# A change to a kernel

A Trainium2 kernel in raw Bass. Each change is traced through the code before it is run; then its result is given, and at the end why.

## The inputs

From the reference program:

~~~python
D_MODEL = 1024
BATCH = 1
SEQ = 512
DEPTH = 1
HEAD_DIM = 64
DIL_GROUPS = ((128, 1), (512, 4), (2048, 16))
DIL_HEADS_PER_GROUP = 4
N_DIL_HEADS = DIL_HEADS_PER_GROUP * len(DIL_GROUPS)
N_SB_HEADS = 8
DIL_WIDTH = N_DIL_HEADS * HEAD_DIM
DIL_OUT_WIDTH = DIL_HEADS_PER_GROUP * HEAD_DIM
SB_WIDTH = N_SB_HEADS * HEAD_DIM
D_FF = 4 * D_MODEL
BLOCK = 128
RMS_EPS = 1e-6
NEG_INF = -1e30
IN_COLS = 3 * DIL_WIDTH + 3 * SB_WIDTH + 2 * D_MODEL
SPLITS = (DIL_WIDTH, 2 * DIL_WIDTH, 3 * DIL_WIDTH,
          3 * DIL_WIDTH + SB_WIDTH, 3 * DIL_WIDTH + 2 * SB_WIDTH, 3 * DIL_WIDTH + 3 * SB_WIDTH,
          3 * DIL_WIDTH + 3 * SB_WIDTH + D_MODEL)
CHUNK = 64
N_META = 16
EPS = 1e-6
POOL_WIDTH = 512
POOL_GROUPS = 4
POOL_GROUP_DIM = POOL_WIDTH // POOL_GROUPS
POOL_WINDOWS = (2, 4, 8, 16)
GLA_HEADS = 4
GLA_DK = 64
GLA_DV = 128
GLA_KEY = GLA_HEADS * GLA_DK
GLA_VAL = GLA_HEADS * GLA_DV
GLA_GATE_RANK = 16
GLA_TAU = 16.0
D_FF_2 = 4 * D_MODEL
def setup_inputs(seed=0):
    out = dict(first_inputs(seed))
    for name, value in second_inputs(seed + 1).items():
        if name != "x":
            out[name + "_2"] = value
    return out
def setup_inputs(seed=0):
    import zlib
    import numpy as np
    out = dict(_drawn_inputs(seed))
    spreads = {}
    factors = {'norm_mix_g': 4.122,
     'b_gate': 8.0,
     'b_gate_2': 3.797,
     'gla_norm_2': 4.107,
     'norm_mlp_g': 4.287}
    for name, (base, spread) in spreads.items():
        noise = np.random.default_rng([zlib.crc32(name.encode()), seed]).standard_normal(out[name].shape)
        drawn = base * np.exp(spread * noise) if base else spread * noise
        out[name] = __import__('jax').numpy.asarray(drawn.astype(out[name].dtype))
    for name, factor in factors.items():
        out[name] = (out[name] * factor).astype(out[name].dtype)
    return out
~~~

## The kernel

This version passes the check below. Parts that the changes do not touch are left out, as marked.

~~~python
from contextlib import ExitStack
import concourse.bass as bass
from concourse import mybir
F32 = mybir.dt.float32
F32R = mybir.dt.float32r
I32 = mybir.dt.int32
BF16 = mybir.dt.bfloat16
U32 = mybir.dt.uint32
ALU = mybir.AluOpType
ACT = mybir.ActivationFunctionType
AX_X = mybir.AxisListType.X
P = 128
DM = 1024
KT = DM // P
S1 = 512
META = 16
S2 = META + S1
ONE, ALL, REAL = 1, 2, 3
HALF2 = S2 // 2
DH = 64
# ... lines 21 to 25 left out
HB = 256
# ... lines 27 to 31 left out
CH, NCH = 64, 9
# ... lines 33 to 36 left out
LEVELS = (64, 32, 16, 8, 4, 2)
# ... lines 38 to 40 left out
T_QKV_A, T_GATE_A, T_QKV_B, T_GATE_B, T_UP_A, T_UP_B, T_OUT, T_MLP = 0, 18, 26, 38, 46, 54, 62, 70
# ... lines 42 to 55 left out
def make_loads():
    loads, t = [], 0
    def add(name, at, kt, slabs):
        nonlocal t
        loads.append((name, at, kt, slabs, t))
# ... lines 61 to 65 left out
    def rows(name, base):
# ... lines 67 to 69 left out
    rows("w_in_rows", 14 * P)
    wide("w_in", 3 * DIL_W + 3 * SB_W, 8)
    wide("w_in", 3 * DIL_W, 8)
    rows("w_in_rows", 3 * DIL_W + 8 * P)
# ... lines 74 to 141 left out
def build(nc, d):
# ... lines 143 to 148 left out
    def weight_view(name, at, kt, cols):
        if name == "pool_mix":
            return d["w_pool_mix_2"][0].rearrange("g c e -> c g e")
        if name in ("mlp_out", "mlp_out_2"):
            c, i = at
            w = d["w_mlp_out" if name == "mlp_out" else "w_ff2_2"][0]
            return w[c * DM:(c + 1) * DM, i * 256:(i + 1) * 256].rearrange("(k p) n -> p k n", p=P)
        if name == "w_in_rows":
            i, col = at
# ... lines 158 to 161 left out
        return w[:, at:at + cols].rearrange("(k p) n -> p k n", p=P)
    ctx = ExitStack()
    with ctx:
# ... lines 165 to 173 left out
        F = sb("F", [P, 2, S2])
        SQ = sb("SQ", [P, 2, META + S2])
        SS, RS = sb("SS", [P, S2]), sb("RS", [P, S2])
        RS1 = SS[:, 0:S1]
        ident, ones = sb("ident", [P, P]), sb("ones", [P, P], F32R)
# ... lines 179 to 201 left out
        ps = ctx.enter_context(nc.psum_tensor("ps", [P, 8, 512], F32))
        def region(at, *shape):
# ... lines 204 to 206 left out
            assert at + n <= AR, (at, shape)
            v = arena[:, at:at + n]
# ... lines 209 to 223 left out
        Sg = [F[:, :, :].rearrange("p a b -> p (a b)"), SQ[:, :, :].rearrange("p a b -> p (a b)")]
        Vs = [SQ[:, :, :].rearrange("p a b -> p (a b)")[:, 0:DM].rearrange("p (c x) -> p c x", c=4),
              F[:, :, :].rearrange("p a b -> p (a b)")[:, 0:DM].rearrange("p (c x) -> p c x", c=4)]
        PTb = [region(13072, 2, 512), region(14096, 2, 512)]
# ... lines 228 to 297 left out
        sb_scores, sb_rest, sb_take, sb_scan, sb_probs = (
            sem("sb_scores"), sem("sb_rest"), sem("sb_take"), sem("sb_scan"), sem("sb_probs"))
        newest_ready = sem("newest_ready")
        qk_hi, qk_lo = sem("qk_hi"), sem("qk_lo")
        sb_pt_psum, sb_pt_copied, sb_pv = sem("sb_pt_psum"), sem("sb_pt_copied"), sem("sb_pv")
# ... lines 303 to 341 left out
        def parity_rows(r):
            return slice(CH - CH * r, 2 * CH - CH * r)
# ... lines 344 to 368 left out
        def sums_split(norm):
            buf = (BB if norm in (0, 3) else AA)[:, :, :, :].rearrange("p a k n -> p (a k n)")
            at = 0 if norm == 0 else 4 * 7 * HB
            return buf[:, at:at + S1], buf[:, at + S1:at + 2 * S1]
# ... lines 373 to 427 left out
            return ps[:, 2 + a // 2, a % 2 * 256:a % 2 * 256 + 256] if value_start(t) == T_V_A else ps[:, 4 + a, :]
        def value_blocks(w, t):
            return w[:, t % 2, :].rearrange("p (k n) -> p k n", k=4 if value_start(t) == T_V_A else 2)
        def raw_slab(t):
            p, half, kt, n = slab[t]
            if value_start(t) is not None:
                return raw[:, p % 2, half * DM:(half + 1) * DM].rearrange("p (k n) -> p k n", k=KT)
            return raw_half(p % 2, half, kt, n)
        def lr_slab(col):
            return w_slab(wh, T2_LR % 2, KT)[:, :, col:col + 16]
        def first_raw(q):
            return raw[:, 0, q * S1:(q + 1) * S1].rearrange("p (k t n) -> p t k n", k=2, t=2)
        def first_weights(w, q):
            return w[:, :, q * 256:(q + 1) * 256].rearrange("p t (k n) -> p t k n", k=2)
        def w_slab(w, slot, kt):
            return w[:, slot, 0:kt * P].rearrange("p (k n) -> p k n", k=kt)
        def by_block(ap):
            return ap.rearrange("p (n c r) -> p n r c", n=4, c=4)
        def by_class(ap):
            return ap.rearrange("p (c i) -> p i c", c=4)
        def oa_bank(k):
            return 7 - k % 2
        def oT_view(k):
            return ps[:, oa_bank(k), 0:2 * P].rearrange("p (a c r) -> p a c r", a=2, c=4)
        def oa_view(t, n):
            return t[:, 0:2, n * P:(n + 1) * P].rearrange("p a (r c) -> p a c r", c=4)
        def dil_unit(u):
            n, jp = 3 - u // 2, u % 2
            nb, w = 1 if n == 0 else 2, 32 * (n + 1)
            return n, jp, nb, w, nb * P
        def qk_high(i):
            return (Bh if i < 4 else Bl)[:, 2 + i % 4, 0:S1]
        def qk_plain(i):
            return qb[:, i, :] if i < 4 else kb[:, i - 4, :]
        def sb_unit(w):
            n, hp = 3 - w // 4, w % 4
# ... lines 464 to 469 stand in the diff
            return 7 - n % 2
        def level_ref(y):
            l, j = y // 2, y % 2
            c0 = 1 if l < len(LEVELS) else 0
            b = LEVELS[l] if l < len(LEVELS) else CH
            at = b // 2 - 1 if l < len(LEVELS) else CH - 1
            v = bS[:, j, c0 * CH:(c0 + 8) * CH].rearrange("p (a b) -> p a b", b=b)
            return v, v[:, :, at:at + 1].to_broadcast([P, S1 // b, b]), b
        U_DIAG, U_END, U_START = 2 * len(LEVELS), 2 * len(LEVELS) + 2, 2 * len(LEVELS) + 4
        def exp_no(y):
            return y if y < U_DIAG else y - 2
        NORMED, HIDDEN = {ONE: (Bh, Bl), REAL: (Ah, Al)}, {ONE: (Ah, Al), REAL: (Bh, Bl)}
        MLPS = {ONE: (T_MLP, N_HID, first_mlp), REAL: (T2_MLP, N2_HID, second_mlp)}
        block = ctx.enter_context(nc.Block())
        @block.sync
        def _(sp):
            def load_x(i):
                at = slice(i * 256, (i + 1) * 256)
                sp.dma_start(xnat[:, :, at], d["x"][0].rearrange("(a p) d -> p a d", p=P)[:, :, at])\
                  .then_inc(x_in[i], 16)
            def params():
                row = 0
                for name, n in (("norm_mlp_g", 8), ("norm_final_g", 8), ("norm_mix_2", 8),
                                ("norm_ffn_2", 8), ("norm_final_2", 8), ("b_gate", 16), ("b_gate_2", 2),
                                ("pool_scale_2", 4), ("gla_norm_2", 4)):
                    v = d[name] if len(d[name].shape) == 1 else d[name][0]
                    sp.dma_start(vrow[row:row + n, :], v.rearrange("(a b) -> a b", b=P)).then_inc(params_in, 16)
                    row += n
                sp.dma_start(mnat[0:META, :], d["meta_tokens_2"]).then_inc(params_in, 16)
                for i in range(2):
                    sp.dma_start(wgu[16 * i:16 * i + 16, :], d["w_gate_up_2"][0]).then_inc(params_in, 16)
            def load(p):
                name, at, kt, n, t = loads[p]
                if p >= 2:
                    sp.wait_ge(lo_ready, loads[p - 2][4] + loads[p - 2][3])
                view = weight_view(name, at, kt, n * P)
# ... lines 506 to 563 left out
        def _(pool):
# ... lines 565 to 570 left out
            after(pool.memset(ident[:, :], 0.0))
            pool.memset(ones[:, :].bitcast(F32), 1.0).then_inc(consts_ready, 1)
            pool.affine_select(out=ident[:, :], in_=ident[:, :], compare_op=ALU.not_equal, fill=1.0, base=0,
# ... lines 574 to 583 left out
            for c in range(4):
                rows = slice(32 * c, 32 * c + 32)
                pool.iota(DI0[rows, :], pattern=[[-1, 256]], base=P + c, channel_multiplier=4).then_inc(di_ready, 1)
                pool.wait_ge(di_ready, 2 * c + 1)
                pool.iota(DI4[rows, :], pattern=[[-1, 128]], base=96, channel_multiplier=1).then_inc(di_ready, 1)
# ... lines 589 to 644 left out
            def s13_sums(which, c, q):
# ... lines 646 to 648 left out
                rows, cols = w[c * DM:(c + 1) * DM, :], slice(q * 256, (q + 1) * 256)
                right = slice(q * 256 + P, (q + 1) * 256)
# ... lines 651 to 655 left out
                for o, s in ((0, S3), (1, S1_)):
                    at = slice(q * 256 + o * P, q * 256 + o * P + P)
                    pool.dma_start(blk(sums[:, s]), rows[0:S1, at].rearrange("(k p) n -> p k n", p=P))                        .then_inc(s13_base, 16)
                pool.wait_ge(s13_base, 32 * u + 32)
                for kappa, s in ((0, S3), (1, S1_)):
                    pool.dma_start(blk(sums[:, s]), rows[kappa * S1:(kappa + 1) * S1, right]
# ... lines 662 to 730 left out
        def _(act):
            act.dma_start(grow[0:KT, :], d["norm_mix_g"][0].rearrange("(a b) -> a b", b=P)).then_inc(gain_in, 16)
            def convert(t):
# ... lines 734 to 740 left out
                if t == T2_LR:
                    act.activation(lr_slab(0), raw_slab(t)[:, :, 0:16], ACT.Copy).then_inc(hi_ready, 1)
                else:
                    act.activation(w_slab(wh, t % 2, kt), raw_slab(t), ACT.Copy).then_inc(hi_ready, 1)
            def split(n, dst, src):
                act.wait_ge(f_ready, staged(n))
                act.activation(dst, src, ACT.Copy).then_inc(hi_split, 1)
# ... lines 748 to 753 left out
            def feed(norm, n, m, col, kind, dst=None, ready=None):
# ... lines 755 to 758 left out
                act.activation((Ah if dst is None else dst)[:, m, 0:width(kind)], X[:, m, S2 - width(kind):S2],
                               ACT.Copy, scale=vecT[:, col + m:col + m + 1]).then_inc(hi_split, 1)
                if m < KT - 1:
                    square(norm, m, kind)
            def stats(norm):
                act.wait_ge(consts_ready, 3)
                act.wait_ge(stat_done, norm + 1)
                act.activation(RS[:, 0:S1], ps[:, 7, :], ACT.Sqrt, bias=epsb[:, 0:1], scale=1.0 / DM)\
                   .then_inc(sqrt_ready, 1)
            def gate(t, g, col=None):
                act.wait_ge(evac_done, t + 1)
                act.activation(g, g, ACT.Tanh, bias=halfb[:, col:col + 1] if col is not None else 0.0,
                               scale=0.5).then_inc(gate_done, 1)
            def strassen_chunk(which, c):
# ... lines 773 to 776 left out
                def slab_weights(j):
# ... lines 778 to 780 left out
                    act.activation(w_slab(wh, j % 2, KT), raw_half((p0 + i) % 2, j % 2, KT, 2), ACT.Copy)\
                       .then_inc(hi_ready, 1)
                def upper_left(q):
                    act.wait_ge(w_landed[(p0 + 4 + q) % 2], landed_count(p0, 4 + q) + 64 * c)
                    act.activation(blk(Sh[:, 0:S1]), quarter(p0 + 4 + q, 0, 0), ACT.Copy).then_inc(a11_hi, 1)
                def first_sums(q):
                    act.wait_ge(s13_sum[q % 2], 16 * pairs + 32 * (q // 2) + 32)
                    act.activation(Sh[:, S1:3 * S1], first_and_third(q), ACT.Copy).then_inc(s13_hi, 1)
                def second_sum(q):
                    act.wait_ge(s2_sum, pairs + q + 1)
                    act.activation(wh[:, 0, S1:DM], sums[:, S2_], ACT.Copy).then_inc(s2_hi, 1)
                def fourth_sum(q):
                    act.wait_ge(s4_sum, pairs + q + 1)
                    act.activation(wh[:, 0, 0:S1], sums[:, S4], ACT.Copy).then_inc(s4_hi, 1)
                def last_sums(q):
                    act.wait_ge(s4_sum, pairs + q + 1)
                    act.activation(wh[:, 0, :], sums[:, S4:S2_ + 1].rearrange("p s n -> p (s n)"), ACT.Copy)\
                       .then_inc(s4_hi, 1)
                def lower(q):
                    act.activation(lower_slot(wh), lower_pair(p0 + 4 + q), ACT.Copy).then_inc(hi_ready, 2)
                for j in range(8):
# ... lines 802 to 814 left out
                    if j < 4:
                        act.activation(hidden_part(Hh, k, B11, 2), first_half(k)[:, 0:2].rearrange("p b n -> p (b n)"),
                                       ACT.Copy).then_inc(hid_hi, 1)
                    else:
                        act.activation(hidden_part(Hh, k, T2_, 2), second_half[:, 0:2].rearrange("p b n -> p (b n)"),
                                       ACT.Copy).then_inc(hid_hi, 1)
# ... lines 821 to 823 left out
                        act.activation(hidden_part(Hh, k, T4, 3), second_half[:, 2:5].rearrange("p b n -> p (b n)"),
                                       ACT.Copy).then_inc(hid_hi, 1)
# ... lines 826 to 830 left out
                for q in range(4):
# ... lines 832 to 841 left out
                    else:
                        act.wait_ge(blk_done, done + 5)
                        act.wait_ge(w_landed[p0 % 2], landed_count(p0, 8) + 64 * c)
                        act.activation(w_slab(wh, 0, KT), raw_half(p0 % 2, 0, KT, 2), ACT.Copy).then_inc(hi_ready, 1)
                        act.wait_ge(slab_done, t + 16)
                        act.activation(w_slab(wh, 1, KT), raw_half(p0 % 2, 1, KT, 2), ACT.Copy).then_inc(hi_ready, 1)
            def mlp_last():
                t0, n0, w = T_MLP + 16 * (CHUNKS - 1), N_HID, width(ONE)
                for j in range(16):
# ... lines 851 to 855 left out
                    else:
# ... lines 857 to 866 left out
                        act.activation(SQ2[:, m % 2, :], x, ACT.Square, scale=vecT[:, G_FIN + m:G_FIN + m + 1])\
                           .then_inc(sq2_ready, 1)
                        act.activation(Bh[:, m, META:S2], x, ACT.Copy, scale=gain2[:, m:m + 1])\
                           .then_inc(hi_split, 1)
                        if m == 0:
                            act.activation(Bh[:, :, 0:META], meta2, ACT.Copy).then_inc(meta_hi, 1)
                    if j == 7:
                        convert(t + 2)
                for i, (sums_done, n, sq) in enumerate(((ss_done, 16, SS[:, 0:S1]), (ss2_done, 8, SS2[:, META:S2]))):
                    act.wait_ge(sums_done, n)
                    act.activation(first_sums_hi[:, i], sq, ACT.Copy).then_inc(first_hi, 1)
# ... lines 878 to 885 left out
            def block_high(hi, src, i):
                act.activation(two(hi, i), src, ACT.Copy).then_inc(tw_hi, 1)
            def mlp_tokens():
                t0, Hh = T_TOK - 8, hidden_high(REAL)
                squares, fourths = 8 * 2 * (CHUNKS - 1), 4 * 2 * (CHUNKS - 1)
                for j in range(8):
# ... lines 892 to 905 left out
                    if j < 4:
                        act.activation(hidden_part(Hh, k, B11, 2), first_half(k)[:, 0:2].rearrange("p b n -> p (b n)"),
                                       ACT.Copy).then_inc(hid_hi, 1)
                    else:
                        act.activation(hidden_part(Hh, k, T2_, 2), second_half[:, 0:2].rearrange("p b n -> p (b n)"),
                                       ACT.Copy).then_inc(hid_hi, 1)
                        act.wait_ge(t4_diff, fourths + k + 1)
                        act.activation(hidden_part(Hh, k, T4, 3), second_half[:, 2:5].rearrange("p b n -> p (b n)"),
                                       ACT.Copy).then_inc(hid_hi, 1)
# ... lines 915 to 923 left out
                act.activation(rows_of(RU), ps[:, 4:6, :], ACT.Copy).then_inc(mid_read, 1)
# ... lines 925 to 928 left out
                act.activation(rows_of(R22), ps[:, 6:8, :], ACT.Copy).then_inc(mid_read, 1)
# ... lines 930 to 937 left out
                def square_out(src, col, n):
                    if n > 0:
                        act.wait_ge(y_sq, n)
                    act.activation(waste[:, 0:src.shape[1]], src, ACT.Square, scale=DM ** -0.5,
# ... lines 942 to 954 left out
                for a in range(2):
# ... lines 956 to 960 left out
                    act.activation(out_tile(a)[:, S1:DM], out_tile(a)[:, S1:DM], ACT.Copy, scale=r_tok[:, a:a + 1])\
# ... lines 962 to 964 left out
            def x_copy(m):
                act.wait_ge(act_ready, N_MIX + m + 1)
                act.activation(X[:, m, META:S2], ps[:, X_BANKS[m % 6], :], ACT.Copy).then_inc(xt_copied_act, 1)
            def x_hi(m):
                act.wait_ge(xt_psum, m + 1)
                act.activation(Ah[:, m, 0:S1], ps[:, X_BANKS[m % 6], :], ACT.Copy,
                               scale=vecT[:, G_MIX + m:G_MIX + m + 1]).then_inc(hi_split, 1)
# ... lines 972 to 995 left out
            for t in range(T_QKV_A + 3, T_GATE_A):
                convert(t + 1)
                if t == T_QKV_A + 9:
                    act.wait_ge(vec_ready, 1)
                    act.activation(halfb[:, :], vecT[:, B_GATE:B_GATE + 16], ACT.Copy, scale=0.5)\
                       .then_inc(halfb_ready, 1)
                if T_QKV_A + 5 <= t < T_QKV_A + 13:
                    if t == T_QKV_A + 5:
                        act.wait_ge(x_diag, 5)
                    act.activation(*class_order(t - T_QKV_A - 5, Bh, Ah), ACT.Copy).then_inc(class_hi, 1)
            convert(T_GATE_A + 1)
            act.wait_ge(halfb_ready, 1)
            def dil_exp(u):
# ... lines 1009 to 1011 left out
                for b in range(2):
                    x = 2 * u + b
                    act.activation(Lg[u % 2][:, b, 0:ncol], Lg[u % 2][:, b, 0:ncol], ACT.Exp,
                                   bias=stat[:, 1, x:x + 1], scale=0.125,
                                   accum_out=stat[:, 2, x:x + 1]).then_inc(probs_ready, 1)
            def dil_copy(u):
# ... lines 1018 to 1020 left out
                if u >= 2:
                    act.wait_ge(pv_done, u - 1)
                act.activation(PT[u % 2][:, :, 0:ncol], ps[:, 4:6, 0:ncol], ACT.Copy).then_inc(pt_copied, 1)
            def dil_scale(u):
                _, jp, _, w, c1 = dil_unit(u)
                ncol = c1 + 2 * w
                act.wait_ge(rden_done, u + 1)
                for b in range(2):
                    x = 2 * u + b
                    act.activation(Lg[u % 2][:, b, 0:ncol], Lg[u % 2][:, b, 0:ncol], ACT.Copy,
                                   scale=stat[:, 3, x:x + 1]).then_inc(p_norm, 1)
            def oa_hi_copy(k):
                act.wait_ge(pv_done, 2 * k + 2)
                act.activation(oa_view(Bh, 3 - k), oT_view(k), ACT.Copy).then_inc(oa_hi, 1)
            def qk_high_copy(i):
                act.wait_ge(evac_done, T_QKV_B + i + 1)
                act.activation(qk_high(i), qk_plain(i), ACT.Copy).then_inc(qk_hi, 1)
            for u in range(DIL_STEPS):
                if u >= 1:
                    convert(T_GATE_A + u + 1)
                if 0 <= u - 3 < 8:
                    dil_copy(u - 3)
                if 0 <= u - 2 < 8:
                    dil_scale(u - 2)
                if 0 <= u - 1 < 8:
                    dil_exp(u - 1)
                if u >= 5 and u % 2 == 1:
                    oa_hi_copy((u - 5) // 2)
                if 1 <= u <= 8:
                    gate(T_GATE_A + u - 1, GA[:, u - 1, :], u - 1)
                if u > 8:
                    qk_high_copy(u - 9)
            for t in range(T_GATE_A + DIL_STEPS, T_GATE_B):
                convert(t + 1)
                if t - 1 < T_V_B:
                    qk_high_copy(t - 1 - T_QKV_B)
# ... lines 1057 to 1075 stand in the diff
                act.activation(Bh[:, 2:6, n * P:(n + 1) * P],
                               ps[:, ob_bank(n), :].rearrange("p (a b) -> p a b", a=4), ACT.Copy).then_inc(ob_hi, 1)
            for i in range(SB_STEPS):
                if i % 2 == 0 and i < 16:
# ... lines 1080 to 1089 stand in the diff
                    gate(T_GATE_B + i // 2 - 1, GB[:, i // 2 - 1, :], 8 + i // 2 - 1)
            for t in range(T_UP_A + SB_STEPS - 16, T_UP_B + 1):
                convert(t + 1)
            for m in range(KT):
                convert(T_UP_B + m + 2)
                split(N_MERGE + m, Ah[:, m, 0:S1], F[:, (N_MERGE + m) % 2, 0:S1])
            act.preload_act_table(ACT.Sqrt)
            for m in range(KT):
                if m >= 1:
                    convert(T_OUT + m + 1)
                feed(1, N_MLP + m, m, G_MLP, ONE, Bh, lambda: act.wait_ge(evac_done, T_OUT + m + 1))
            convert(T_MLP + 1)
            stats(1)
            mlp(ONE)
            def decay_exp():
                act.preload_act_table_set(EXP_LN_SET)
                for j in range(2):
                    u, e = UU[:, j, :], E2
                    act.wait_ge(u_ready, 2)
                    if j == 1:
                        act.wait_ge(la_ready, 1)
                    act.activation(e, u, ACT.Abs).then_inc(u_abs, 1)
                    act.wait_ge(u_abs, j + 1)
                    act.activation(e, e, ACT.Exp, scale=-1.0).then_inc(u_exp, 1)
                    act.wait_ge(u_exp, j + 1)
                    act.activation(e, e, ACT.Ln, bias=1.0).then_inc(u_ln, 1)
                for j in range(2):
                    act.wait_ge(bs_ready, j + 1)
                    act.activation(ebe[:, j, :], bS[:, j, CH - 1:PADL:CH], ACT.Exp, scale=1.0 / TAU)\
                       .then_inc(ebe_ready, 1)
            def job(what):
                kind = what[0]
                if kind == "decay":
                    decay_exp()
                elif kind == "v_rows":
                    h = what[1]
                    act.wait_ge(vr_psum, h + 1)
                    act.activation(Vn[:, 0:4, h * P:(h + 1) * P],
                                   ps[:, 6 + h % 2, :].rearrange("p (m d) -> p m d", m=4), ACT.Copy)\
                       .then_inc(vr_copied, 1)
                    if h == 3:
                        act.wait_ge(vr_psum, 5)
                        act.activation(Vn[0:CH, 4, :], ps[0:CH, 6, :], ACT.Copy).then_inc(vr_copied, 1)
                elif kind == "unit_d":
# ... lines 1134 to 1139 left out
                    if y < U_START:
# ... lines 1141 to 1143 left out
                        act.activation(e, e, ACT.Exp, scale=-1.0 / TAU).then_inc(d_exp, 1)
                    else:
                        act.wait_ge(qk_ready, y - 2 + 1)
                        act.activation(e, bS[:, j, CH:], ACT.Exp, scale=1.0 / TAU).then_inc(d_exp, 1)
                elif kind == "unit_mm":
                    y = what[1]
                    if U_END <= y < U_START:
                        j = y - U_END
                        act.wait_ge(kn_psum, j + 1)
                        act.activation(Kn[:, j, :], ps[:, 6 + j, :], ACT.Copy).then_inc(kn_copied, 1)
# ... lines 1154 to 1175 left out
            def evac(t):
# ... lines 1177 to 1180 left out
                elif T2_R <= t < T2_PM:
# ... lines 1182 to 1185 left out
                    act.activation(G2[:, i % 2, :], sr[:, i, :], ACT.Tanh, scale=0.5).then_inc(silu_tanh, 1)
# ... lines 1187 to 1216 left out
        def _(dve):
# ... lines 1218 to 1258 left out
            def scaled(t, dst, kind, rows=P):
                scale = RS[0:rows, META:S2] if kind == REAL else RS[0:rows, 0:width(kind)]
                dve.wait_ge(slab_done, t + 1)
                dve.tensor_tensor(tokens(dst, kind), dense_psum(t, kind)[0:rows], tokens(scale, kind), ALU.mult)\
# ... lines 1263 to 1461 left out
            def mlp_tokens():
# ... lines 1463 to 1527 left out
                for i in range(2):
                    y, of = out_tile(2 + i), slice(i * S1, (i + 1) * S1)
# ... lines 1530 to 1629 left out
            for a in range(4):
                dve.tensor_scalar(diag_hi[:, a * P:(a + 1) * P], ident[:, :], stat[:, 4, 8 + a:9 + a], None, ALU.mult)\
                   .then_inc(x_diag, 1)
            dve.wait_ge(x_diag, 4)
            for a in range(4):
                dve.scalar_tensor_tensor(out=diag_lo[:, a * P:(a + 1) * P], in0=ident[:, :],
# ... lines 1636 to 1643 left out
            def value_rows(dst, t, r):
                dve.wait_ge(slab_done, t + 1)
                narrow = value_start(t) == T_V_A
                cols = slice(0, 256) if narrow else slice(256, 768) if t < T_GATE_A else slice(0, S1)
                for a in range(4):
                    mul = dve.tensor_scalar(dst[:, a, cols], value_part(t, a), r[:, a:a + 1], None, ALU.mult)
# ... lines 1650 to 1670 left out
            def dil_softmax(u):
# ... lines 1672 to 1684 left out
                two = slice(2 * u, 2 * u + 2)
# ... lines 1686 to 1688 left out
            def dil_norm(u):
                two = slice(2 * u, 2 * u + 2)
# ... lines 1691 to 1717 left out
            def qk_low_part(i):
                dve.wait_ge(qk_hi, i + 1)
                dve.tensor_tensor(qk_low[:, i, :], qk_plain(i), qk_high(i), ALU.subtract).then_inc(qk_lo, 1)
            for t in range(T_GATE_A + DIL_STEPS, T_GATE_B + 1):
                qkv_b(t - 1)
                if t < T_GATE_B:
                    convert(t + 1)
                if t == T_GATE_A + DIL_STEPS:
                    for i in range(t - 1 - T_QKV_B):
                        qk_low_part(i)
                elif t - 2 < T_V_B:
                    qk_low_part(t - 2 - T_QKV_B)
            def sb_probs_of(w):
                nk = sb_unit(w)[2]
                after, s = rest(w, nk, 1), pair(Sg[w % 2], nk)
                newest = NEWEST[:, 512 - nk:512][:, ::-1]
                dve.wait_ge(sb_rest, w + 1)
                if w == 0:
                    dve.wait_ge(newest_ready, 3)
                for b in range(2):
                    dve.tensor_tensor_scan(after[:, b, ::-1], after[:, b, ::-1], newest, 0.0,
                                           ALU.mult, ALU.max).then_inc(sb_scan, 1)
                dve.wait_ge(sb_scan, 2 * w + 2)
                dve.wait_ge(sb_take, w + 1)
                dve.tensor_tensor(s, s, after, ALU.mult).then_inc(sb_probs, 1)
            def merge_a(m):
                gated(T_UP_A + m, m, GA[:, m, :], GA[:, m, :], ONE)
            def ob_lo(k):
                n = 3 - k
                dve.wait_ge(ob_hi, k + 1)
                dve.tensor_tensor(Bl[:, 2:6, n * P:(n + 1) * P],
                                  ps[:, ob_bank(n), :].rearrange("p (a b) -> p a b", a=4),
                                  Bh[:, 2:6, n * P:(n + 1) * P], ALU.subtract).then_inc(ob_ready, 1)
            for i in range(SB_STEPS):
                if i % 2 == 0 and 2 <= i <= 16:
                    scaled(T_GATE_B + i // 2 - 1, GB[:, i // 2 - 1, :], ONE)
                elif i > 16:
                    merge_a(i - 17)
                if i >= 16:
# ... lines 1757 to 1764 stand in the diff
                merge_a(m)
                convert(T_UP_A + m + 2)
            for m in range(KT):
                t = T_UP_B + m
                n = N_MERGE + m
                f = F[:, n % 2, 0:S1]
                if m >= 2:
                    dve.wait_ge(act_ready, n - 1)
                gated(t, 8 + m, GB[:, m, :], f, ONE)
                dve.wait_ge(evac_done, t + 1)
                dve.tensor_tensor(f, f, GA[:, m, :], ALU.add).then_inc(f_ready, 1)
                convert(t + 2)
                if m >= 1:
                    split(n - 1, Al[:, m - 1, 0:S1], F[:, (n - 1) % 2, 0:S1], Ah[:, m - 1, 0:S1])
            split(N_MERGE + 7, Al[:, 7, 0:S1], F[:, (N_MERGE + 7) % 2, 0:S1], Ah[:, 7, 0:S1])
            for m in range(KT):
                if m >= 1:
                    convert(T_OUT + m + 1)
                add_half(T_OUT + m, m, ONE)
                feed(1, N_MLP + m, m, G_MLP, ONE, Bh, Bl)
            convert(T_MLP + 1)
            stats(1)
            mlp(ONE)
            def first_stats():
                dve.wait_ge(stat_done, 3)
                dve.tensor_scalar(RS1, ps[:, 7, :], 1.0 / DM, EPS, ALU.mult, ALU.add).then_inc(ms1_step, 1)
                dve.wait_ge(ms1_step, 1)
                dve.tensor_scalar(RS[:, META:S2], RS1, EPS, None, ALU.mult).then_inc(ms1_step, 1)
                dve.wait_ge(ms1_step, 2)
                dve.scalar_tensor_tensor(out=RS[:, META:S2], in0=ps[:, 6, :], scalar=1.0 / DM, in1=RS[:, META:S2],
                                         op0=ALU.mult, op1=ALU.add)
                dve.tensor_scalar(RS[:, 0:META], ps[:, 5, 0:META], 1.0 / DM, EPS, ALU.mult, ALU.add)\
                   .then_inc(ms_ready, 1)
                dve.wait_ge(sqrt_ready, 3)
                dve.reciprocal(RS[:, :], RS[:, :]).then_inc(rstd_ready, 1)
# ... lines 1800 to 1869 left out
            def job(what):
# ... lines 1871 to 1964 left out
                elif kind == "o_norm":
# ... lines 1966 to 1969 left out
                    for q in range(2):
                        half = slice(q * 4 * CH, (q + 1) * 4 * CH)
# ... lines 1972 to 2022 left out
        def _(pe):
# ... lines 2024 to 2048 left out
            def value_unit(t, Oh, Ol):
# ... lines 2050 to 2053 left out
                for k in range(k0, k0 + tiles):
                    for a in range(4):
                        of = slice(a * P, (a + 1) * P)
# ... lines 2057 to 2072 left out
            def slab_with_stats(t, ops, kind, ready, sums, at):
                slab_start(t)
                products(t, t % 2, KT, *ops, 0, kind, 0, at, ready)
                sums()
                products(t, t % 2, KT, *ops, 0, kind, at, KT, ready).then_inc(slab_done, 1)
            def strassen_chunk(which, c):
# ... lines 2079 to 2082 left out
                upper, lower = slice(0, S1), slice(S1, DM)
# ... lines 2084 to 2139 left out
            def mlp_tokens():
# ... lines 2141 to 2144 left out
                def turn(bank, m0, token, first):
                    for m in range(4):
                        mm = pe.matmul(ps[:, bank, m * P:(m + 1) * P], X[:, m0 + m, META + token:META + token + P],
                                       ident[:, :], is_transpose=True, start=(first and m == 0), stop=False,
# ... lines 2149 to 2193 left out
            def turn_x(m):
# ... lines 2195 to 2200 left out
                for a in range(4):
                    mm = pe.transpose(ps[:, X_BANKS[m % 6], a * P:(a + 1) * P],
                                      xnat[:, a, m * P:(m + 1) * P], ident[:, :])
                mm.then_inc(xt_psum, 1)
            def turn_vectors():
                pe.wait_ge(params_in, 16 * 12)
                pe.wait_ge(gain_ready, 1)
                pe.transpose(ps[:, 5, 0:G_MIX], vrow[0:G_MIX, :], ident[0:G_MIX, 0:G_MIX]).then_inc(vec_psum, 1)
                for m in range(KT):
                    mm = pe.transpose(ps[:, 4, m * META:(m + 1) * META], mnat[0:META, m * P:(m + 1) * P],
                                      ident[0:META, 0:META])
                mm.then_inc(meta_psum, 1)
            def warm(n):
                for _ in range(n):
                    pe.matmul(ps[:, 1, 0:P], ident[:, :], ident[:, :], start=True, stop=True)
# ... lines 2216 to 2218 left out
            pe.transpose(ps[:, 5, 0:KT], grow[0:KT, :], ident[0:KT, 0:KT]).then_inc(gain_psum, 1)
# ... lines 2220 to 2269 left out
            for t in range(2, T_GATE_A):
# ... lines 2271 to 2288 left out
                if t == T_V_A - 2:
                    pe.wait_ge(x_diag, 5)
                    for c in range(4):
                        mm = pe.transpose(ps[:, 6, c * P:(c + 1) * P], RS[:, c:S1:4], ident[:, :])
                    mm.then_inc(r_turned, 1)
            def dil_scores(u):
# ... lines 2295 to 2297 left out
                for b in range(2):
                    rows = slice(DH * b, DH * b + DH)
                    pe.matmul(ps[:, 2 + b, 0:c1], qa[rows, jp, n * P:(n + 1) * P],
                              ka[rows, jp, (n + 1 - nb) * P:(n + 1) * P], start=True, stop=True)
                for g in (1, 2):
                    i, col = 2 * g + jp, c1 + (g - 1) * w
                    for c in range(4):
                        for b in range(2):
                            rows = slice(DH * b, DH * b + DH)
                            mm = pe.matmul(ps[32 * c:32 * c + 32, 2 + b, col:col + w],
                                           qa[rows, i, n * P + 32 * c:n * P + 32 * c + 32],
                                           ka[rows, i, c * P:c * P + w], start=True, stop=True)
                mm.then_inc(scores_done, 1)
            def dil_turn(u):
# ... lines 2312 to 2318 left out
                for b in range(2):
                    for i in range(nb):
                        pe.transpose(ps[:, 4 + b, i * P:(i + 1) * P], lg[:, b, i * P:(i + 1) * P], ident[:, :])
                for b in range(2):
                    if n < 2:
                        mm = pe.transpose(ps[0:2 * w, 4 + b, c1:c1 + P], lg[:, b, c1:c1 + 2 * w], ident[:, :])
                        continue
                    for g in range(2):
                        mm = pe.transpose(ps[0:w, 4 + b, c1 + g * P:c1 + (g + 1) * P],
                                          lg[:, b, c1 + g * w:c1 + (g + 1) * w], ident[:, :])
                mm.then_inc(pt_psum, 1)
            def dil_pv(u):
# ... lines 2331 to 2343 left out
                if n < 2 and jp == 0:
                    pe.wait_ge(vs_landed, 64)
                for g in (1, 2):
                    for c in range(4):
                        for b in range(2):
                            j, at = 2 * jp + b, jp * P + 32 * c
                            if n < 2:
                                if g == 2:
                                    mm = pe.matmul(ps[DH * b:DH * b + DH, oa_bank(k), at:at + 32],
                                                   Vs[n][0:2 * w, c, j * DH:(j + 1) * DH],
                                                   PT[u % 2][0:2 * w, b, c1 + 32 * c:c1 + 32 * c + 32],
                                                   start=False, stop=True, skip_group_check=True)
                                continue
                            head = 4 * g + 2 * jp + b
                            col, at = c1 + (g - 1) * P + 32 * c, jp * P + 32 * c
                            mm = pe.matmul(ps[DH * b:DH * b + DH, oa_bank(k), at:at + 32],
                                           Vna[0:w, c, head * DH:(head + 1) * DH], PT[u % 2][0:w, b, col:col + 32],
                                           start=False, stop=(g == 2), skip_group_check=True)
                mm.then_inc(pv_done, 1)
            pe.wait_ge(late_scaled, 2)
            for u in range(DIL_STEPS):
                full_slab(T_GATE_A + u, Ah, Al, 0, ONE)
                if 0 <= u - 2 < 8:
                    dil_turn(u - 2)
                if u % 2 == 0 and 0 <= u - 4 < 8:
                    dil_pv(u - 4)
                    dil_pv(u - 3)
                if u < 8:
                    dil_scores(u)
            for t in range(T_GATE_A + DIL_STEPS, T_GATE_B):
                if t < T_V_B:
                    full_slab(t, Ah, Al, 0, ONE)
                    continue
                if t == T_V_B:
                    pe.wait_ge(pt_copied, 8)
                    pe.wait_ge(oa_ready, 4)
# ... lines 2380 to 2394 stand in the diff
                n, hp, nk = sb_unit(w)
# ... lines 2396 to 2407 stand in the diff
                pe.wait_ge(sb_pt_copied, w + 1)
                if w == 0:
                    pe.wait_ge(evac_done, T_GATE_B)
                if hp == 0 and w >= 8:
                    pe.wait_ge(ob_ready, w // 4 - 1)
                for i in range(n + 1):
                    for b in range(2):
                        h = 2 * hp + b
                        mm = pe.matmul(ps[DH * b:DH * b + DH, ob_bank(n), hp * P:(hp + 1) * P],
                                       Vnb[:, i, h * DH:(h + 1) * DH], PTb[w % 2][:, b, i * P:(i + 1) * P],
                                       start=(i == 0), stop=(i == n), skip_group_check=True)
                mm.then_inc(sb_pv, 1)
            for i in range(SB_STEPS):
                if i < 16:
                    t = T_GATE_B + i // 2
                    if i % 2 == 0:
                        slab_start(t)
                    mm = products(t, t % 2, KT, Ah, Al, 0, ONE, 4 * (i % 2), 4 * (i % 2) + 4)
                    if i % 2:
                        mm.then_inc(slab_done, 1)
                else:
# ... lines 2429 to 2441 stand in the diff
            for t in range(T_UP_B, T_OUT):
                full_slab(t, Bh, Bl, 2, ONE)
            for t in range(T_OUT, T_MLP):
                full_slab(t, Ah, Al, 0, ONE, split_ready(N_MERGE) if t == T_OUT else None)
            mlp(ONE)
            def first_stats():
                pe.wait_ge(meta_sums, 2)
                pe.wait_ge(first_lo, 1)
                pe.matmul(ps[:, 7, :], ones[:, :], first_sums_hi[:, 0], start=True, stop=False)
                pe.matmul(ps[:, 7, :], ones[:, :], first_sums_lo[:, 0], start=False, stop=True)
                pe.wait_ge(first_lo, 2)
                pe.matmul(ps[:, 6, :], ones[:, :], first_sums_hi[:, 1], start=True, stop=False)
                pe.matmul(ps[:, 6, :], ones[:, :], first_sums_lo[:, 1], start=False, stop=True)
                pe.matmul(ps[:, 5, 0:META], ones[:, :], meta_sums_hi, start=True, stop=False)
                pe.matmul(ps[:, 5, 0:META], ones[:, :], meta_sums_lo, start=False, stop=True).then_inc(stat_done, 1)
            pe.wait_ge(meta_split, 1)
            slab_with_stats(T2, (Bh, Bl), ALL, split_ready(N2_MIX), first_stats, 6)
            def job(what):
                kind = what[0]
                if kind == "gate_up":
                    pe.wait_ge(evac_done, T2_LR + 1)
                    pe.wait_ge(ms_ready, 2)
                    for j in range(2):
                        for half in range(2):
                            mm = pe.matmul(ps[:, 4 + 2 * j + half, 0:HALF2], wgu[:, j * P:(j + 1) * P],
                                           lr[0:32, half * HALF2:(half + 1) * HALF2], start=True, stop=True)
                        mm.then_inc(gu_psum, 1)
                elif kind == "v_rows":
                    h = what[1]
                    pe.wait_ge(evac_done, T2_V + h + 1)
                    if h >= 2:
                        pe.wait_ge(vr_copied, h - 1)
                    else:
                        pe.wait_ge(u_ready, 2)
                    for m in range(4):
                        mm = pe.transpose(ps[:, 6 + h % 2, m * P:(m + 1) * P], v2[:, h, m * P:(m + 1) * P], ident[:, :])
                    mm.then_inc(vr_psum, 1)
                    if h == 3:
                        pe.wait_ge(vr_copied, 3)
                        for g in range(4):
                            mm = pe.transpose(ps[0:CH, 6, g * P:(g + 1) * P], v2[:, g, 4 * P:PADL], ident[:, :])
                        mm.then_inc(vr_psum, 1)
                elif kind == "unit_mm":
# ... lines 2485 to 2502 left out
                    else:
                        for m in range(4):
                            mm = pe.transpose(ps[:, 6 + j, m * P:(m + 1) * P], Kp[:, j, m * P:(m + 1) * P], ident[:, :])
                        mm.then_inc(kn_psum, 1)
                elif kind == "kv":
# ... lines 2508 to 2511 left out
                    for j in range(2):
                        for c in range(8):
                            i, rows = c // 2, slice(CH * (c % 2), CH * (c % 2) + CH)
                            for hh in range(2):
                                b = 64 * hh
                                mm = pe.matmul(ps[b:b + 64, 4 + 2 * j + c % 2, i * P:(i + 1) * P],
                                               Kn[rows, j, i * P + b:i * P + b + 64],
                                               Vn[rows, i, (2 * j + hh) * P:(2 * j + hh + 1) * P], start=True, stop=True)
                        mm.then_inc(kv_psum, 1)
                elif kind == "o_mm":
# ... lines 2522 to 2528 left out
                    for hh in range(2):
                        h = 2 * j + hh
                        for c, i, q, r in chunks:
                            rows = parity_rows(r)
                            mm = pe.matmul(ps[CH * q:CH * q + CH, 4 + 2 * hh + r, i * P:(i + 1) * P],
                                           sc[rows, j, hh * 4 * CH + c // 2 * CH:hh * 4 * CH + (c // 2 + 1) * CH],
                                           Vn[rows, (c + 1) // 2, h * P:(h + 1) * P],
# ... lines 2536 to 2546 left out
                elif kind == "o_scale":
# ... lines 2548 to 2550 left out
                    for hh in range(2):
                        pe.wait_ge(o_copied, 2 * j + hh + 1)
                        for r in range(2):
                            for i in range(2):
                                e = 2 * i + r
                                mm = pe.transpose(ps[:, 1 + 2 * hh, e * P:(e + 1) * P],
                                                  On[:, hh, (2 * r + i) * P:(2 * r + i + 1) * P], ident[:, :])
# ... lines 2558 to 2609 left out
~~~

## The check

Each version is built for the chip and then run in the instruction-level simulator with its race detector on. The run must end, and the outputs must be finite and agree with the reference within bounds. A version can fail by a data race, a semaphore race, a deadlock, NaN or inf, wrong values, a read of memory that it has not written, or a refusal by the build. The simulator fills memory that was never written with NaN and refuses most reads of bytes that still belong to an earlier tile.

## Change 1, to the kernel above

~~~diff
--- before.py
+++ after.py
@@ -464,6 +464,16 @@
             return n, hp, P * (n + 1)
         def pair(buf, nk):
             return buf[:, 0:2 * nk].rearrange("p (a b) -> p a b", a=2)
+        SB_DOUBLE = 8
+        def sb_step(i, lag):
+            w = i - lag
+            if w < SB_DOUBLE:
+                return [w] if w >= 0 else []
+            return [w, w + 1] if w % 2 == 0 and w < 16 else []
+        def sb_columns(w):
+            nk = sb_unit(w)[2]
+            at = nk * (w % 2) if w >= SB_DOUBLE else 0
+            return slice(at, at + nk)
         def rest(w, nk, shift=0):
             return Cs[w % 2][:, :, 512 - nk + shift:512 + shift]
         def ob_bank(n):
@@ -1057,19 +1067,20 @@
             act.preload_act_table(ACT.Sigmoid)
             def sb_sigmoids(w):
                 n, hp, nk = sb_unit(w)
+                score = ps[:, 2:4, sb_columns(w)]
                 act.wait_ge(sb_scores, w + 1)
                 if w >= 2:
                     act.wait_ge(sb_probs, w - 1)
-                act.activation(rest(w, nk), ps[:, 2:4, 0:nk], ACT.Sigmoid, scale=-0.125).then_inc(sb_rest, 1)
+                act.activation(rest(w, nk), score, ACT.Sigmoid, scale=-0.125).then_inc(sb_rest, 1)
                 if w >= 2:
                     act.wait_ge(sb_pt_psum, w - 1)
-                act.activation(pair(Sg[w % 2], nk), ps[:, 2:4, 0:nk], ACT.Sigmoid, scale=0.125).then_inc(sb_take, 1)
+                act.activation(pair(Sg[w % 2], nk), score, ACT.Sigmoid, scale=0.125).then_inc(sb_take, 1)
             def sb_copy(w):
                 nk = sb_unit(w)[2]
                 act.wait_ge(sb_pt_psum, w + 1)
                 if w >= 2:
                     act.wait_ge(sb_pv, w - 1)
-                act.activation(PTb[w % 2][:, :, 0:nk], ps[:, 4:6, 0:nk], ACT.Copy).then_inc(sb_pt_copied, 1)
+                act.activation(PTb[w % 2][:, :, 0:nk], ps[:, 4:6, sb_columns(w)], ACT.Copy).then_inc(sb_pt_copied, 1)
             def ob_hi_copy(k):
                 n = 3 - k
                 act.wait_ge(sb_pv, 4 * k + 4)
@@ -1080,10 +1091,10 @@
                     convert(T_GATE_B + i // 2 + 1)
                 elif i >= 16:
                     convert(T_UP_A + i - 16 + 1)
-                if 0 <= i - 3 < 16:
-                    sb_copy(i - 3)
-                if 0 <= i - 1 < 16:
-                    sb_sigmoids(i - 1)
+                for w in sb_step(i, 3):
+                    sb_copy(w)
+                for w in sb_step(i, 1):
+                    sb_sigmoids(w)
                 if i >= 7 and (i - 7) % 4 == 0:
                     ob_hi_copy((i - 7) // 4)
                 if i % 2 == 0 and 2 <= i <= 16:
@@ -1757,8 +1768,8 @@
                     convert(T_UP_A + i - 16 + 1)
                 elif i % 2 == 0:
                     convert(T_GATE_B + i // 2 + 1)
-                if 0 <= i - 1 < 16:
-                    sb_probs_of(i - 1)
+                for w in sb_step(i, 1):
+                    sb_probs_of(w)
                 if i >= 7 and (i - 7) % 4 == 0:
                     ob_lo((i - 7) // 4)
             for m in range(SB_STEPS - 17, KT):
@@ -2380,15 +2391,16 @@
                 value_unit(t, Ah, Al)
             def sb_scores_mm(w):
                 n, hp, nk = sb_unit(w)
-                if w >= 1:
+                cols = sb_columns(w)
+                if w == 0:
+                    pe.wait_ge(qk_lo, 8)
+                elif w < SB_DOUBLE or w % 2 == 0:
                     pe.wait_ge(sb_take, w)
-                else:
-                    pe.wait_ge(qk_lo, 8)
                 qh, ql, kh, kl = qk_high(hp), qk_low[:, hp, :], qk_high(4 + hp), qk_low[:, 4 + hp, :]
                 for i, (q, k) in enumerate(((qh, kh), (qh, kl), (ql, kh))):
                     for b in range(2):
                         rows = slice(DH * b, DH * b + DH)
-                        mm = pe.matmul(ps[:, 2 + b, 0:nk], q[rows, n * P:(n + 1) * P], k[rows, 0:nk],
+                        mm = pe.matmul(ps[:, 2 + b, cols], q[rows, n * P:(n + 1) * P], k[rows, 0:nk],
                                        start=(i == 0), stop=(i == 2))
                 mm.then_inc(sb_scores, 1)
             def sb_turn(w):
@@ -2396,12 +2408,13 @@
                 pe.wait_ge(sb_probs, w + 1)
                 if w == 0:
                     pe.wait_ge(evac_done, T_GATE_B)
-                if w >= 1:
+                if 1 <= w < SB_DOUBLE or w % 2 == 0 and w > 0:
                     pe.wait_ge(sb_pt_copied, w)
+                at = sb_columns(w).start
                 for b in range(2):
                     for i in range(n + 1):
-                        mm = pe.transpose(ps[:, 4 + b, i * P:(i + 1) * P], pair(Sg[w % 2], nk)[:, b, i * P:(i + 1) * P],
-                                          ident[:, :])
+                        mm = pe.transpose(ps[:, 4 + b, at + i * P:at + (i + 1) * P],
+                                          pair(Sg[w % 2], nk)[:, b, i * P:(i + 1) * P], ident[:, :])
                 mm.then_inc(sb_pt_psum, 1)
             def sb_pv_mm(w):
                 n, hp, nk = sb_unit(w)
@@ -2429,13 +2442,13 @@
                     if i == 16:
                         pe.wait_ge(oa_ready, 4)
                     full_slab(T_UP_A + i - 16, Bh, Bl, 0, ONE)
-                if 0 <= i - 2 < 16:
-                    sb_turn(i - 2)
+                for w in sb_step(i, 2):
+                    sb_turn(w)
                 if i % 2 == 0 and 0 <= i - 4 < 16:
                     sb_pv_mm(i - 4)
                     sb_pv_mm(i - 3)
-                if i < 16:
-                    sb_scores_mm(i)
+                for w in sb_step(i, 0):
+                    sb_scores_mm(w)
             for t in range(T_UP_A + SB_STEPS - 16, T_UP_B):
                 full_slab(t, Bh, Bl, 0, ONE)
             pe.wait_ge(ob_ready, 4)
~~~

### Trace

1. Hunks in order.
- Helpers: `SB_DOUBLE = 8`, `sb_step(i, lag)` and `sb_columns(w)` are added.
- ACT: `sb_sigmoids` reads `ps[:, 2:4, sb_columns(w)]`, and `sb_copy` reads `ps[:, 4:6, sb_columns(w)]`.
- ACT loop: copies run at lag 3 and sigmoids at lag 1, through `sb_step`.
- DVE loop: `sb_probs_of` runs at lag 1 through `sb_step`.
- PE `sb_scores_mm`: output columns move in banks 2 and 3, and `sb_take` is waited on only for w < 8 or even w.
- PE `sb_turn`: output columns move in banks 4 and 5, and `sb_pt_copied` is waited on only for w < 8 or even w.
- PE loop: turns run at lag 2 and scores at lag 0, through `sb_step`.

2. Schedule by hand.
- `sb_step(0,0)` is [0] and `sb_step(7,0)` is [7]. `sb_step(8,0)` is [8, 9], `sb_step(9,0)` is [], `sb_step(14,0)` is [14, 15], and `sb_step(16,0)` is [].
- With lag 3, i = 11 gives [8, 9] and i = 17 gives [14, 15].
- Every w from 0 to 15 appears once per lag, in rising order, so the totals of the semaphores that these calls raise once per unit stay at 16 per kind, provided that `SB_STEPS` exceeds 17. Its value is left out. The old loop needed `i - 3` to reach 15, thus i = 18, so 17 is covered.

3. Columns. For w = 8..11, n = 1 and nk = 256, so even w takes 0:256 and odd w takes 256:512. For w = 12..15, nk = 128, giving 0:128 and 128:256. The largest end is 512 fp32, exactly one 2 KiB bank. Bounds and bank limit hold. Reader and writer use the same function, so no unwritten bytes are read.

4. Does the second `start=True` in a bank spoil the first unit? `sb_scores_mm(8)` issues i = 0, 1, 2 for both b before `sb_scores_mm(9)` begins. The Trainium skill's PSUM page says that the first matmul's flag clears the bits over the bank and the quadrants, and not the data. Group 8 is already complete when group 9 clears the bits, and no later matmul adds to columns 0:256. The values survive. Each b keeps one row tile and one bank, so two row tiles never write into one bank.

5. Deadlock around the transition.
- PE i = 8: `sb_turn(6)`, pv(4), pv(5), scores(8) waiting for `sb_take` >= 8, then scores(9).
- ACT i = 9: copy(6), then sigmoids(8) and sigmoids(9). Sigmoids(9) needs `sb_probs` >= 8 (DVE i = 8) and `sb_pt_psum` >= 8, from turn(7) at PE i = 9.
- PE i = 10: turn(8) needs `sb_pt_copied` >= 8, from copy(7) at ACT i = 10. Turn(9) needs `sb_probs` >= 10, from DVE i = 9. Then come pv(6), pv(7), and scores(10) with `sb_take` >= 10, from ACT i = 9.
- ACT i = 11: copy(9) needs `sb_pv` >= 8, met by pv(7) at PE i = 10. Sigmoids(11) needs `sb_pt_psum` >= 10, from turn(9).
- Last trip: at PE i = 16, turn(14) and turn(15), with `sb_probs` >= 16 from DVE i = 15. ACT i = 17 copies both, and PE i = 18 does pv(14) and pv(15).
- `ob_hi_copy(2)` at ACT i = 15 needs `sb_pv` >= 12, from pv(11) at PE i = 14. No cycle is formed.

6. Buffer reuse. `Cs[w % 2]` and `Sg[w % 2]` are still guarded by `sb_probs` >= w-1 and `sb_pt_psum` >= w-1, and `PTb[w % 2]` by `sb_pv` >= w-1. These lines are unchanged and w still rises by one, so units w and w+2 stay separated. For scores columns, scores(10) overwrites 0:256 after `sb_take` >= 10, when sigmoids 8 and 9 have both finished. The transposes do the same: turn(10) waits for `sb_pt_copied` >= 10. Bytes are safe.

7. What about the bank rather than the bytes? The removed wait is the one on odd w. For w = 9 the condition `w < SB_DOUBLE or w % 2 == 0` is false, so PE issues the six matmuls of scores(9) into `ps[:, 2 + b, 256:512]` directly after scores(8).
- The end of scores(8) does `mm.then_inc(sb_scores, 1)`, making it 9.
- ACT passes `act.wait_ge(sb_scores, w + 1)` with w = 8 at exactly 9. Its next wait, `sb_probs` >= 7, comes from DVE's unit 6, two units older.
- ACT then reads `ps[:, 2:4, 0:256]` on all 128 partitions, while PE writes columns 256:512 of the same banks 2 and 3 on all 128 partitions.
- Before that wait ACT has only copy(6), which needs turn(6), issued by PE ahead of scores(8). Nothing on ACT depends on scores(9) before sigmoids(8). Nothing on PE depends on sigmoids(8) before scores(9).

The two accesses are unordered. The PSUM page states that a collision is per bank and 32-partition quadrant, that disjoint columns still collide, and that TensorE writing against ScalarE reading raises `PSUM_COLLISION` with wrong read data. The old code ordered this with `pe.wait_ge(sb_take, w)` for every w >= 1.

8. Does it recur? Scores(11), (13) and (15) have the same shape, so there are four pairs. Since the semaphore fires at the end of unit 8's last matmul and unit 9's matmuls are already queued behind it, overlap is the likely timing, unless ACT is late. The second sigmoid of unit 8 (`sb_take`) also reads the banks, though later.

9. Transposes. Turn(9) no longer waits for `sb_pt_copied` >= 9. It waits for `sb_probs` >= 10 only, and that does not depend on copy(8). ACT copy(8) starts at `sb_pt_psum` >= 9, so its read of banks 4 and 5 at 0:256 is unordered with PE's writes at 256:512. This is a second place of the same kind.

10. Legality: a strided PSUM slice over two banks as an ACT input is the old form with a shifted start, 4-byte aligned. PE outputs stay within one bank each. A build refusal is not indicated.

11. Weighing. Values, counts, bounds and progress close. The remaining fault is the unordered bank sharing, met first at scores(9) against sigmoids(8), and again at turn(9) against copy(8). A detector looking only at bytes would miss it, because the columns are disjoint. A detector that counts bank conflicts reports it. The forecast is a data race in the form of a PSUM bank conflict on banks 2 and 3.

Verdict before the run: it fails with a data race (chance of passing: 25 in 100).

### Result

The version failed with a data race.

~~~text
PsumBankConflict: PSUM bank conflict (core 0): Activation READ(ps) and the earlier PE WRITE(ps) both use PSUM bank 2, partitions 0-31, and nothing orders them: the earlier instruction is PE instruction #1595 and engine Activation is only synchronized with PE instructions through #1590.
Prior Instruction I-6329 :  PE Matmult out=[dt.float32@ps_set+1280:[[4096, 128], [1, 256]]] in=[dt.float32r@BB_set+5808:[[8448, 64], [1, 256]], dt.float32r@qk_low_set+640:[[4096, 64], [1, 128]]] start_tensor_calc=False stop_tensor_calc=True tile_size=(64, 128) tile_position=(0, 0) 
Current Instruction I-1134 : ACT Activation wait:S[sb_probs]>=7 out=[dt.float32@arena_set+768:[[19456, 128], [513, 2], [1, 256]]] in=[dt.float32@ps_set+1024:[[4096, 128], [512, 2], [1, 256]], 0, -0.125, 0] func=ActivationFunctionType.Sigmoid  update:S[sb_rest]++1
~~~

## Trying a fix

Step 7 found it: ps_set+1280 is bank 2, column 256, in `sb_scores_mm(9)`; the Activation waiting `sb_probs` >= 7 is `sb_sigmoids(8)`, ordered only through PE #1590. Step 9's turn(9) against copy(8) needs the same cure: readers of an even unit must await its pair's last PE write.

~~~diff
--- before.py
+++ after.py
@@ -1069,5 +1069,5 @@
                 n, hp, nk = sb_unit(w)
                 score = ps[:, 2:4, sb_columns(w)]
-                act.wait_ge(sb_scores, w + 1)
+                act.wait_ge(sb_scores, w + 1 if w < SB_DOUBLE else w // 2 * 2 + 2)
                 if w >= 2:
                     act.wait_ge(sb_probs, w - 1)
@@ -1078,5 +1078,5 @@
             def sb_copy(w):
                 nk = sb_unit(w)[2]
-                act.wait_ge(sb_pt_psum, w + 1)
+                act.wait_ge(sb_pt_psum, w + 1 if w < SB_DOUBLE else w // 2 * 2 + 2)
                 if w >= 2:
                     act.wait_ge(sb_pv, w - 1)
~~~

For w = 8 and 9 both readers now wait for 10, so the pair's PE writes precede either ACT read; the kept `sb_take` and `sb_pt_copied` waits at even w order the next pair after both reads. The risk is a deadlock, yet scores(9) waits for nothing new and turn(9) needs only `sb_probs` >= 10, which does not depend on copy(8). Left-out users of banks 2 to 5 are a smaller doubt. Chance of passing: 90 in 100.

The patched version passed the check.

The run confirms that the pair wait in `sb_sigmoids` cures the reported conflict; the patched version was not run on a chip. It gives up reading unit 8 while scores(9) is written. The cause's "needs the same cure" is false for turn(9): copy(8) already waits for `sb_pv` >= 7, which pv(6) supplies after turn(9). The `sb_copy` hunk, not tested alone, adds no order. The forecast's doubt about left-out users did not materialize.

## Why change 1 failed

The rule comes from the Trainium skill's PSUM page: two engines collide per bank and 32-partition quadrant, disjoint columns included. Before the change, the `sb_take` wait on every unit after the first kept each unit's products behind the previous unit's reads.

Results on a chip would be at risk: by the PSUM page, overlapping accesses raise `PSUM_COLLISION` and colliding readers mostly get wrong data. Whether the two overlap on a chip was not tested.

The trace in hindsight. The forecast was right, by the real cause, and step 7 decided it. Recounted, step 7's six matmuls, step 8's four pairs and step 5's semaphore values hold. Step 9 is false, and so is the part of step 11 that repeats it: copy(8) also waits for `sb_pv` >= 7, and PE issues pv(6), which brings `sb_pv` to 7, after turn(9) in the same trip, so the read of banks 4 and 5 comes after turn(9)'s writes. The same holds for copies 10, 12 and 14.

The result settles step 11's doubt whether a detector counts by bank or by bytes: it counts by bank. The message does not name step 9's second place. Step 2 rested on `SB_STEPS`, which is left out.

To carry over. When two units are packed into disjoint columns of one PSUM bank and the producer's wait between them is dropped, check that some chain of waits, direct or through other semaphores, still orders the first unit's reads and the second unit's writes, either way round, where they share a quadrant, since engines conflict per bank and quadrant rather than per column.
